# A change to a kernel

A Trainium2 kernel in raw Bass. Each change is traced through the code before it is run; then its result is given, and at the end why.

## The inputs

From the reference program:

~~~python
D_MODEL = 1024
BATCH = 1
SEQ = 256
DEPTH = 2
CHUNK = 64
Q_BLOCK = 128
EPS = 1e-6
SB_HEAD_DIM = 64
SB_WIDTH = D_MODEL // 2
SB_HEADS = SB_WIDTH // SB_HEAD_DIM
CONV_WIDTH = D_MODEL // 2
CONV_KERNEL = 31
EVEN_IN = 3 * SB_WIDTH + 2 * CONV_WIDTH
EVEN_MIX = SB_WIDTH + CONV_WIDTH
DIFF_HEAD_DIM = 64
DIFF_HEADS = D_MODEL // (2 * DIFF_HEAD_DIM)
DIFF_V_DIM = 2 * DIFF_HEAD_DIM
DIFF_QK_WIDTH = DIFF_HEADS * 2 * DIFF_HEAD_DIM
ODD_IN = 2 * DIFF_QK_WIDTH + DIFF_HEADS * DIFF_V_DIM
ODD_MIX = DIFF_HEADS * DIFF_V_DIM
ALIBI_MAX_EXP = 8.0
N_GROUPS = 4
EXPERTS_PER_GROUP = 8
N_EXPERTS = N_GROUPS * EXPERTS_PER_GROUP
TOP_K = 2
D_EXPERT = D_MODEL // 2
MOE_BLOCK = 256
N_EVEN = (DEPTH + 1) // 2
N_ODD = DEPTH // 2
kernel_name = "hybrid_stickbreak_conformer_diffattn_hmoe"
~~~

The reference program's inputs, by name, type and shape:

~~~text
x: float32 [1, 256, 1024]
c: float32 [1, 1024]
w_ada: float32 [2, 1024, 6144]
b_ada: float32 [2, 6144]
mix_norm_g: float32 [2, 1024]
ffn_norm_g: float32 [2, 1024]
even_w_in: float32 [1, 1024, 2560]
conv_b_glu: float32 [1, 1024]
conv_dw: float32 [1, 31, 512]
conv_dw_b: float32 [1, 512]
conv_ln_g: float32 [1, 512]
conv_ln_b: float32 [1, 512]
even_w_out: float32 [1, 1024, 1024]
odd_w_in: float32 [1, 1024, 3072]
qk_norm_q: float32 [1, 64]
qk_norm_k: float32 [1, 64]
lambda_q1: float32 [1, 64]
lambda_k1: float32 [1, 64]
lambda_q2: float32 [1, 64]
lambda_k2: float32 [1, 64]
diff_sub_g: float32 [1, 128]
odd_w_out: float32 [1, 1024, 1024]
moe_w_group: float32 [2, 1024, 4]
moe_b_group: float32 [2, 4]
moe_w_router: float32 [2, 1024, 32]
moe_b_router: float32 [2, 32]
moe_w_gate: float32 [2, 32, 1024, 512]
moe_w_up: float32 [2, 32, 1024, 512]
moe_w_down: float32 [2, 32, 512, 1024]
~~~

## The kernel

This version passes the check below. Parts that the changes do not touch are left out, as marked.

~~~python
import math
from contextlib import ExitStack
import concourse.bass as bass
from concourse import mybir
P = 128
F32 = mybir.dt.float32
BF16 = mybir.dt.bfloat16
I32 = mybir.dt.int32
U32 = mybir.dt.uint32
ALU = mybir.AluOpType
ACT = mybir.ActivationFunctionType
AX = mybir.AxisListType
# ... lines 13 to 17 left out
def build_trunk(nc, x, c, w_ada, b_ada, mix_norm_g, ffn_norm_g, even_w_in, conv_b_glu, conv_dw, conv_dw_b,
# ... lines 19 to 21 left out
    _, S, D = x.shape
    TB = S // P
    KD = D // P
    TAPS, CONV = conv_dw.shape[1:]
    CB = CONV // P
# ... lines 27 to 29 left out
    NH = D // P
    NG = moe_w_group.shape[2]
    NE, _, F = moe_w_gate.shape[1:]
# ... lines 33 to 35 left out
    WIDE = P // SLOT
    EP = NE // WIDE
# ... lines 38 to 42 left out
    HALF = 512
    MOST = 768
    END_BANK = 2
    RING = 4
# ... lines 47 to 52 left out
    with ctx:
        def sb(name, shape, dt=F32):
            return ctx.enter_context(nc.sbuf_tensor(name, shape, dt))
        def sem(name):
            return ctx.enter_context(nc.semaphore(name))
        RINGT = sb("weight_ring", [P, RING, 8 * 1024])
        X = sb("x_tokens", [P, TB, D])
        HT = sb("h_or_mix_T", [P, KD, S])
        GATE = sb("gate_rows", [P, 2, D])
        PART = sb("ada_partials", [P, 4, 256])
        ROWS = PART[:, :, :].rearrange("p g n -> p (g n)")
        SHIFT = sb("shift", [P, 4, KD])
        SCALE = sb("scale", [P, 4, KD])
        GAIN = sb("norm_gain", [P, 4, KD])
        BADA = sb("ada_bias", [P, 12, KD])
        CCOL = sb("cond_cols", [P, 3, KD])
        IDENT = sb("ident", [P, P])
        NEGS = sb("neg_tri_and_one", [P, 2, P])
        NEGTRI, NEGONE = NEGS[:, 0, :], NEGS[:, 1, :]
        ONES = sb("ones", [P, P])
        BEFORE = sb("before", [P, P], BF16)
# ... lines 74 to 104 left out
        U = sb("phase_region", [P, 9984])
        def part_of(at, *shape, dt=F32):
            n = math.prod(shape)
            words = n if dt == F32 else n // 2
            v = U[:, at:at + words]
            if dt != F32:
                v = v.bitcast(dt)
            if len(shape) == 1:
                return v
            names = "abcd"[:len(shape)]
            return v.rearrange(f"p ({' '.join(names)}) -> p {' '.join(names)}", **dict(zip(names, shape)))
        EXTRA = part_of(0, KD * F)
        XN = part_of(4096, TB, KD, P)
        QTe = part_of(0, NPAIR, S)
        KTe = part_of(1024, NPAIR, S)
        Ve = part_of(2048, TB, NPAIR * P)
        CIN = part_of(3072, CB, S + PAD)
        CSQ = part_of(3072, CB, S)
        CACC = part_of(4288, CB, S)
        SPe = part_of(5312, 2, 2, 3 * P)
        PRe = part_of(6848, 2, 2, 3 * P)
        RSTD = part_of(8384, S)
        WRG = part_of(9216, 2, KD, NG)
        WRE = part_of(9280, 2, KD, NE)
        CROW = part_of(6848, 2, P)
        NROW1 = part_of(7104, D)
# ... lines 131 to 137 stand in the diff
        SCo = part_of(6144, 2, 2, 3 * P)
        PRo = part_of(7680, 3 * P)
        PTo = part_of(8064, 3 * P)
        SQo = [part_of(8448, S), part_of(8960, S)]
        RSo = [part_of(8704, S), part_of(9216, S)]
# ... lines 143 to 148 stand in the diff
        TH = part_of(6656, F)
        HIDDEN = PART[:, :, :].rearrange("p g n -> p (g n)").rearrange("p (a k q) -> p a k q", a=2, k=KF)
        HID, HIDT = HIDDEN[:, 0], HIDDEN[:, 1]
        YS = part_of(7168, D)
        EM = part_of(8192, TB, NE)
        SW = part_of(8448, TB, P)
        SWT = part_of(8704, 2, TB, P)
        TMPA = part_of(9216, TB, P)
        TMPB = part_of(9472, TB, P)
        TMPC = part_of(9728, TB, P)
        PS = ctx.enter_context(nc.psum_tensor("psum", [P, 8, 512], F32))
        slab_in = [sem(f"slab_in_{i}") for i in range(RING)]
        rest_in = [sem(f"rest_in_{i}") for i in range(RING)]
# ... lines 162 to 173 left out
        dve_step = sem("dve_step")
        act_step = sem("act_step")
        cond_exp = sem("cond_exp")
        cond_in_place = sem("cond_in_place")
        cond_negated = sem("cond_negated")
        half_summed = sem("half_summed")
# ... lines 180 to 186 stand in the diff
        ada_copied = sem("ada_copied")
        ada_joined = sem("ada_joined")
        gate_spread = sem("gate_spread")
        ada_ready = sem("ada_ready")
# ... lines 191 to 197 left out
        proj_done = sem("proj_done")
# ... lines 199 to 223 left out
        wout_done = sem("wout_done")
        x_mixed = sem("x_mixed")
        qk_squared = sem("qk_squared")
        qk_mean = sem("qk_mean")
        qk_rstd = sem("qk_rstd")
        qk_out = sem("qk_out")
        v_out = sem("v_out")
# ... lines 231 to 262 left out
        last_quarters = sem("last_quarters")
# ... lines 264 to 269 left out
        up_done = sem("up_done")
# ... lines 271 to 280 left out
        x_added = sem("x_added")
        slot_step = sem("slot_step")
        more = [{n: sem(f"more{L}_{n}") for n in ("slabs", "slots", "dve", "gathered", "gate", "tanh", "up", "turned",
# ... lines 284 to 296 stand in the diff
            return COPIED.index(n) + 1
        def ada(n, at):
            if n in WEIGHTED:
                return ("ada", n, at, ada_weighted, WEIGHTED.index(n) + 1)
            return ("ada", n, at, ada_summed, sums_by(n))
# ... lines 302 to 310 stand in the diff
        MID0 = MOE0[0] + 6 * EP
        assert (6 * UNROLL) % RING == 0 and EP % UNROLL == 0
        GROUP = 6 * UNROLL // RING
        ADDS = 4 * (EP + 1) + 1
        SPOT = ([slab[2] for slab in head_slabs] + list(TURNS[0]) * (6 * EP // RING)
                + [slab[2] for slab in mid_slabs] + list(TURNS[1]) * (6 * EP // RING))
# ... lines 317 to 325 stand in the diff
            return RINGT[:, spot, at * KD * F:(at + 1) * KD * F]
        def filled(n, half):
            spot, at = home(n, half)
            return (slab_in, rest_in)[at][spot]
        def landed(n, half):
            return 16 * sum(home(m, h) == home(n, half) for m in range(n + 1) for h in range(2)
                            if (m, h) <= (n, half) and not (m in MOE0 and h == 0))
        def occupant(n):
            return max(m for m in range(n) if SPOT[m] == SPOT[n])
        def slab_index(kind, arg):
            for n, s in enumerate(head_slabs):
                if s[:2] == (kind, arg):
                    return n
            for n, s in enumerate(mid_slabs):
                if s[:2] == (kind, arg):
                    return MID0 + n
# ... lines 342 to 351 left out
        out_srcs = {"even_out": even_w_out[0].rearrange("(k p) n -> p k n", p=P),
                    "odd_out": odd_w_out[0].rearrange("(k p) n -> p k n", p=P)}
# ... lines 354 to 356 left out
        def wide(n, cols=1024):
            return place(n)[:, 0:KD * cols].rearrange("p (k n) -> p k n", k=KD)
# ... lines 359 to 366 left out
        def slab_free(matrix, quads):
            if matrix < 2:
                return (gate_done, up_done)[matrix], quads
            return down_done, quads * 2
        block = ctx.enter_context(nc.Block())
        def overflow_loads(sp, L):
# ... lines 373 to 375 left out
            with sp.If(count > SLOT):
                with sp.Fori(0, ROUNDS) as r:
                    with sp.Fori(0, NE) as q:
                        step = r * NE + q
                        sp.wait_ge(down_done, 2 * EP * (L + 1))
# ... lines 381 to 385 left out
        def _(sp):
            def load_fixed(n, kind, arg, free=None, rest_free=None):
                if kind == "ada":
                    src = ada_src[arg // 6, :, :, (arg % 6) * D:(arg % 6 + 1) * D]
                    dst = wide(n)
                elif kind == "odd_in":
                    src, dst = odd_in_src[:, :, 1024 * arg:1024 * (arg + 1)], wide(n)
                else:
                    src, dst = out_srcs[kind], wide(n)
                first = ADA_FIRST if kind == "ada" else KD // 2
                if free is not None:
                    sp.wait_ge(*free)
                sp.dma_start(dst[:, 0:first], src[:, 0:first]).then_inc(slab_in[SPOT[n]], 16)
                if rest_free is not None:
                    sp.wait_ge(*rest_free)
                sp.dma_start(dst[:, first:KD], src[:, first:KD]).then_inc(rest_in[SPOT[n]], 16)
            def load_half(n, half):
                kind, arg = head_slabs[n][:2]
                if kind == "ada":
                    cols = slice(half * HALF, (half + 1) * HALF)
                    src, dst = ada_src[0, :, :, arg * D + cols.start:arg * D + cols.stop], wide(n)[:, :, cols]
                else:
                    cols = EVEN_COLS[arg]
                    src = even_in_src[half, :, :, cols]
                    dst = wide(n, cols.stop - cols.start)[:, half * KD // 2:(half + 1) * KD // 2]
# ... lines 411 to 413 left out
                sp.dma_start(dst, src).then_inc((slab_in, rest_in)[half][SPOT[n]], 16)
            LAST = 6 * EP - 2
            def load_unit(L, k, half, quad):
                n = MOE0[L] + k
# ... lines 418 to 420 left out
            def load_quarter(L, k, half):
                n = MOE0[L] + k
# ... lines 423 to 426 left out
            def load_last_down(L):
                n, first_expert = MOE0[L] + LAST, (EP - 1) * WIDE
                sp.wait_ge(*slab_free((LAST - RING) % 6 // 2, EP * (L + 1)))
# ... lines 430 to 432 left out
                sp.wait_ge(*slab_free((LAST + 1 - RING) % 6 // 2, EP * (L + 1)))
                for row, cols, arrived in ((2, slice(0, HALF), last_cols_in), (3, slice(0, HALF), last_cols_in),
                                           (2, slice(HALF, D), filled(n + 1, 0)), (3, slice(HALF, MOST), filled(n + 1, 1)),
                                           (3, slice(MOST, D), end_cols_in)):
# ... lines 437 to 439 left out
            def load_experts(L):
                def load_first(k, half):
                    if k < 2:
# ... lines 443 to 458 stand in the diff
                        sp.wait_ge(*freed)
                        sp.dma_start(by_quarter(EXTRA)[:, experts], gate_src[0, :, experts, 0:QUARTER]).then_inc(extra_in, 16)
                else:
                    sp.wait_ge(scores_done, NH)
                    load_first(0, 0)
                if L == 0:
                    sp.wait_ge(out_half, 1)
                    load_first(2, 1)
                    sp.wait_ge(ada_half, 1)
                    load_first(3, 1)
                    sp.wait_ge(wout_done, 4)
                    load_first(3, 0)
# ... lines 471 to 480 stand in the diff
                    load_first(4, 0)
                sp.wait_ge(first_quarters, 3 * L + 1)
# ... lines 483 to 486 left out
                def follow(turn, k):
                    sp.wait_ge(*slab_free(k % 6 // 2, turn * UNROLL + (EP * L + k // 6 + 1)))
                    for half in range(2):
                        load_unit(L, k + RING, half, turn * UNROLL + (k + RING) // 6)
                for k in range(2, 6 * UNROLL):
                    follow(0, k)
                with sp.Fori(0, EP // UNROLL - 2) as i:
                    for k in range(6 * UNROLL):
                        follow(i + 1, k)
                for k in range(6 * UNROLL - RING - 2):
                    follow(EP // UNROLL - 1, k)
                load_last_down(L)
            sp.dma_start(CCOL[:, 0, :], c.rearrange("o (p k) -> p (o k)", k=KD)).then_inc(cond_in, 16)
# ... lines 500 to 503 left out
            with nc.allow_non_contiguous_dma(reason="small vectors"):
                for n in range(3, len(head_slabs)):
                    if n >= RING:
# ... lines 507 to 509 left out
                            load_half(n, half)
                    else:
# ... lines 512 to 523 stand in the diff
            overflow_loads(sp, 1)
            for u in range(4):
                h, t = divmod(u, 2)
                sp.wait_ge(x_added, 2 * ADDS - 4 + u + 1)
                sp.dma_start(out[0, t * P:(t + 1) * P, h * HALF:(h + 1) * HALF],
                             X[:, t, h * HALF:(h + 1) * HALF]).then_inc(out_stored, 16)
            sp.wait_ge(out_stored, 16 * 4)
        @block.gpsimd
        def _(pool):
# ... lines 533 to 538 left out
            for t, v in ((IDENT, 0.0), (NEGTRI, -1.0), (NEGONE, -1.0), (ONES, 1.0), (ALL, 1.0), (BEFORE, 1.0),
# ... lines 540 to 590 left out
        def _(act):
# ... lines 592 to 603 left out
            norms = [(NROW0[0:4, :], as_rows(b_ada[0, 0:2 * D], 4)),
                     (NROW0[4:6, :], as_rows(mix_norm_g[0], 2))]
            tail_norms = [(NROW1[0:2, :], as_rows(b_ada[0, 3 * D:5 * D], 2)), (NROW1[2:3, :], ffn_norm_g[0:1, :]),
                          (NROW1[3:5, :], as_rows(b_ada[1, 0:2 * D], 2)), (NROW1[5:7, :], as_rows(b_ada[1, 3 * D:5 * D], 2)),
                          (NROW1[7:8, :], mix_norm_g[1:2, :]), (NROW1[8:9, :], ffn_norm_g[1:2, :])]
            rows = [(CROW[0:TAPS * CB, 0, :], conv_dw[0].rearrange("t (b c) -> (t b) c", c=P)),
# ... lines 610 to 614 left out
            rows += [(CROW[r:r + 1, 1, h * HD:(h + 1) * HD], v)
                     for r, v in ((21, qk_norm_q), (22, qk_norm_k)) for h in range(2)]
            assert len(rows) == N_ROWS
            a.preload_act_table_set("natural_log_exp_and_others")
            act.wait_ge(cond_negated, 1)
            a.activation(CCOL[:, 1, :], CCOL[:, 1, :], ACT.Exp, scale=-1.0).then_inc(cond_exp, 1)
            def norm_statistics(stage, t):
# ... lines 622 to 625 left out
                link(a.activation(STAT[:, 2 + t:3 + t], STAT[:, t:t + 1], ACT.Ln, scale=1.0 / D, bias=EPSC[:, 0:1]))
                a.activation(STAT[:, 2 + t:3 + t], STAT[:, 2 + t:3 + t], ACT.Exp, scale=-0.5).then_inc(norm_stat, 1)
            def halves_statistics():
                for u in range(4):
                    h, t = divmod(u, 2)
                    act.wait_ge(x_added, ADDS - 4 + u + 1)
                    link(a.activation(XN[:, t, 4 * h:4 * h + 4, :].rearrange("p k q -> p (k q)"), X[:, t, h * HALF:(h + 1) * HALF],
# ... lines 633 to 652 left out
            def modulate(stage, t):
                act.wait_ge(ada_ready, 3 * stage + 2)
# ... lines 655 to 660 left out
            def copy_partials(n):
                act.wait_ge(ada_summed, sums_by(n))
                a.copy(PART[:, PART_SLOT[n], :], PS[:, ADA_BANK[n], 0:256]).then_inc(ada_copied, 1)
# ... lines 664 to 684 left out
            def take_projection(u):
                act.wait_ge(proj_done, u + 1)
# ... lines 687 to 747 left out
            def moe(L):
# ... lines 749 to 759 left out
                if L == 0:
                    act.dma_start(GATE[:, 0, :], b_ada[1, 2 * D:3 * D].partition_broadcast(P)).then_inc(gate_bias_in, 16)
# ... lines 762 to 775 left out
                for part in (2, 3):
                    act.wait_ge(first_gathered, 4 * L + FIRST_ORDER.index(part) + 1)
# ... lines 778 to 781 left out
                def quad(i, j, last=False):
                    n = i * UNROLL + (EP * L + j)
                    act.wait_ge(gate_done, n + 1)
                    a.activation(TH[:, :], PS[:, 0, :], ACT.Tanh, scale=0.5).then_inc(tanh_done, 1)
                    if not last:
                        spread(i * UNROLL + (EP * L + j + 1 - L), (j + 1) % 2)
# ... lines 788 to 791 left out
                with act.Fori(0, EP // UNROLL - 1) as i:
                    for j in range(UNROLL):
                        quad(i, j)
                for j in range(UNROLL):
                    quad(EP // UNROLL - 1, j, last=j == UNROLL - 1)
# ... lines 797 to 810 left out
            act.dma_start(GATE[:, 1, :], b_ada[1, 5 * D:6 * D].partition_broadcast(P)).then_inc(gate_bias_in, 16)
# ... lines 812 to 823 left out
            def take_values(n):
                act.wait_ge(proj_done, 18 + 16 + n + 1)
                half, t = divmod(n, 2)
                a.copy(Vo[:, t, half * HALF:(half + 1) * HALF], PS[:, 6 if n != 1 else 7, :]).then_inc(v_out, 1)
            for u in range(18):
                if u < 16:
                    act.wait_ge(proj_done, 18 + u + 1)
# ... lines 831 to 833 left out
                if 1 <= u <= 16:
# ... lines 835 to 839 left out
                    a.activation(RSo[w % 2][:, :], RSo[w % 2][:, :], ACT.Exp, scale=-0.5).then_inc(qk_rstd, 1)
# ... lines 841 to 864 left out
        def _(dve):
# ... lines 866 to 872 left out
            v.tensor_scalar(CCOL[:, 1, :], CCOL[:, 0, :], SIGMOID_FLOOR, None, ALU.max).then_inc(cond_negated, 1)
            dve.wait_ge(cond_exp, 1)
            link(v.tensor_scalar(CCOL[:, 1, :], CCOL[:, 1, :], 1.0, None, ALU.add))
            link(v.reciprocal(CCOL[:, 2, :], CCOL[:, 1, :]))
            link(v.tensor_tensor(CCOL[:, 1, :], CCOL[:, 0, :], CCOL[:, 2, :], ALU.mult))
            v.tensor_copy(CREP[:, :, :], CCOL[:, 1, :].unsqueeze(2).broadcast_to([P, KD, 32])).then_inc(cond_in_place, 1)
            def take_modulation(n):
                L, j = divmod(n, 6)
                st = 2 * L + j // 3
                if j % 3 < 2:
                    if n in COPIED:
# ... lines 884 to 894 stand in the diff
                if j in (0, 3):
                    v.tensor_tensor(SHIFT[:, st, :], SHIFT[:, st, :], BADA[:, n, :], ALU.add).then_inc(ada_ready, 1)
                elif j in (1, 4):
                    link(v.tensor_tensor(SCALE[:, st, :], SCALE[:, st, :], BADA[:, n, :], ALU.add))
                    v.scalar_tensor_tensor(out=SCALE[:, st, :], in0=SCALE[:, st, :], scalar=1.0, in1=GAIN[:, st, :],
                                           op0=ALU.add, op1=ALU.mult).then_inc(ada_ready, 1)
                else:
                    if n in WEIGHTED:
                        dve.wait_ge(rows_summed, WEIGHTED.index(n) + 1)
                    else:
                        dve.wait_ge(ada_joined, {5: 1}[n])
                    row = GATE[:, j // 3, :]
                    if L == 0:
                        dve.wait_ge(vectors_in, 16 * N_VECTORS)
                    else:
                        dve.wait_ge(gate_bias_in, 32)
                    link(v.tensor_tensor(row[:, 0:HALF], PS[:, 6, :], row[:, 0:HALF], ALU.add))
                    v.tensor_tensor(row[:, HALF:D], PS[:, JOIN_BANK[n], :], row[:, HALF:D], ALU.add).then_inc(ada_ready, 1)
# ... lines 913 to 920 left out
            def take_half(n, half):
# ... lines 922 to 926 left out
                picked, dst = PICK[:, 0:KD // 2, :], (SHIFT, SCALE)[n][:, 0, ks]
                link(v.tensor_tensor(picked.rearrange("p k q -> p q k"),
                                     PS[:, ADA_BANK[n], half * P:(half + 1) * P].rearrange("p (q k) -> p q k", k=KD // 2),
                                     OWN[:, :].unsqueeze(2).broadcast_to([P, 32, KD // 2]), ALU.mult))
                link(v.tensor_reduce(dst, picked, AX.X, ALU.add))
# ... lines 932 to 935 left out
                if half:
                    ins.then_inc(ada_ready, 1)
                else:
                    link(ins)
            def modulate(stage, t):
                if stage:
                    dve.wait_ge(ada_ready, 3 * stage + 2)
# ... lines 943 to 948 left out
            def add_mixed(L, t, halves=range(2)):
                dve.wait_ge(ada_ready, 9 if L else 3)
                for h in halves:
                    u = 2 * t + h
                    dve.wait_ge(wout_done, 4 * L + u + 1)
                    y = PS[:, mixed_banks[L][u], :]
                    link(v.tensor_tensor(y, y, GATE[:, 0, h * HALF:(h + 1) * HALF], ALU.mult))
                    xs = X[:, t, h * HALF:(h + 1) * HALF]
# ... lines 957 to 983 left out
            for b in range(CB):
                dve.wait_ge(proj_done, b + 1)
                v.tensor_scalar(CIN[:, b, PAD:PAD + S], PS[:, b, 0:S], CV2[:, b:b + 1], None,
                                ALU.add).then_inc(glu_out, 1)
            for b in range(CB):
                dve.wait_ge(proj_done, CB + b + 1)
# ... lines 990 to 1025 left out
            v.tensor_tensor(GATE[:, 0, :], GROW, GATE[:, 0, :], ALU.add).then_inc(ada_ready, 1)
# ... lines 1027 to 1084 left out
            def moe(L):
                stage = 2 * L + 1
                for t in range(TB):
                    add_mixed(L, t, range(2) if t == 0 else range(1, 2))
                    if t == 0:
                        dve.wait_ge(router_packed, 2)
                        dve.wait_ge(ada_ready, 3 * stage + 2)
# ... lines 1092 to 1173 left out
                for part in (1, 0):
                    dve.wait_ge(first_gathered, 4 * L + FIRST_ORDER.index(part) + 1)
# ... lines 1176 to 1180 left out
                dve.wait_ge(ada_ready, 6 * (L + 1))
# ... lines 1182 to 1184 left out
                def quad(i, j, last=False):
# ... lines 1186 to 1203 left out
                    add_combined(i * (4 * UNROLL) + (4 * (EP + 1) * L + 4 * j))
                    dve.wait_ge(t1_done, n + 1)
                    dve.wait_ge(up_done, n + 1)
# ... lines 1207 to 1210 left out
                    if not last:
                        spread(i * UNROLL + (EP * L + j + 1 - L), (j + 1) % 2)
# ... lines 1213 to 1215 left out
                    for h in range(2):
                        dve.wait_ge(down_done, n * 2 + (h + 1))
                        v.tensor_tensor(YS[:, h * HALF:(h + 1) * HALF], PS[:, 6 + h, :],
                                        GATE[:, 1, h * HALF:(h + 1) * HALF], ALU.mult).then_inc(y_ready, 1)
                def finish_columns(n):
                    done = 4 * (EP + 1) * L + 4 * EP
# ... lines 1222 to 1226 left out
                    most, end = slice(HALF, MOST), slice(MOST, D)
                    dve.wait_ge(down_done, n * 2 + 1)
                    scale_cols(6, slice(0, HALF)).then_inc(y_ready, 1)
# ... lines 1230 to 1241 left out
                with dve.Fori(0, EP // UNROLL - 1) as i:
                    for j in range(UNROLL):
                        quad(i, j)
                for j in range(UNROLL):
                    quad(EP // UNROLL - 1, j, last=j == UNROLL - 1)
# ... lines 1247 to 1249 left out
                with dve.If(count > SLOT):
                    v.tensor_scalar(RANK[:, :, :], RANK[:, :, :], float(SLOT2 - SLOT), None, ALU.add).then_inc(m["dve"], 1)
                    with dve.Fori(0, ROUNDS) as r:
# ... lines 1253 to 1260 left out
                        with dve.Fori(0, NE) as q:
# ... lines 1262 to 1293 left out
                            for h in range(2):
                                v.tensor_tensor(YS[:, h * HALF:(h + 1) * HALF], PS[:, 6 + h, :],
                                                GATE[:, 1, h * HALF:(h + 1) * HALF], ALU.mult).then_inc(m["dve"], 1)
                            for u in range(4):
                                t, h = divmod(u, 2)
                                dve.wait_ge(m["combined"], step * 4 + (u + 1))
                                xs = X[:, t, h * HALF:(h + 1) * HALF]
# ... lines 1301 to 1307 stand in the diff
                modulate(2, t)
            dve.wait_ge(lam_exp, 1)
            link(v.tensor_tensor(LAM[:, 4:5], LAM[:, 3:4], LAM[:, 2:3], ALU.subtract))
# ... lines 1311 to 1351 stand in the diff
                if h >= 2:
                    dve.wait_ge(diff_ready, 2 * (h - 1))
                for cc in range(2):
# ... lines 1355 to 1361 left out
            def head_out(h):
                dve.wait_ge(o_rstd, h + 1)
                if h == 0:
                    dve.wait_ge(first_tile_read, 1)
# ... lines 1366 to 1374 stand in the diff
                link(v.reciprocal(st[:, 12:16], st[:, 8:12]))
                v.tensor_scalar(st[:, 16:18], st[:, 14:16], LAM[:, 5:6], None, ALU.mult)
                if h >= 1:
# ... lines 1378 to 1380 left out
                    ins = v.tensor_scalar(SCo[:, h % 2, 0, at], SCo[:, h % 2, 0, at], st[:, 12 + t:13 + t], None, ALU.mult)
                link(ins)
                for t in range(TB):
# ... lines 1384 to 1398 stand in the diff
        def _(pe):
            def mm(out_, lhsT, rhs, first, last, **kw):
                return pe.matmul(out_, lhsT, rhs, start=first, stop=last, **kw)
# ... lines 1402 to 1404 left out
            def slab_ready(n):
                pe.wait_ge(slab_in[SPOT[n]], landed(n, 0))
            def rest_ready(n):
                pe.wait_ge(rest_in[SPOT[n]], landed(n, 1))
            def modulation_sums(n, lo=0, hi=KD):
# ... lines 1410 to 1427 stand in the diff
                elif hi == KD // 2:
                    ins.then_inc(ada_half, 1)
# ... lines 1430 to 1437 left out
            def half_sums(n, half):
                if half:
                    rest_ready(n)
                else:
                    slab_ready(n)
                    if n == 0:
                        pe.wait_ge(cond_in_place, 1)
                for k in range(KD):
                    for g in range(4):
                        at = half * HALF + g * P
                        ins = mm(PS[32 * g:32 * g + 32, ADA_BANK[n], half * P:(half + 1) * P], CREP[:, k, :],
                                 wide(n)[:, k, at:at + P], k == 0, k == KD - 1, skip_group_check=True)
# ... lines 1450 to 1461 stand in the diff
                pe.wait_ge(ada_copied, copies_by(n))
                for g in range(4):
                    bank, at = (6, JOIN_BANK[n])[g // 2], 256 * (g % 2)
                    ins = mm(PS[:, bank, at:at + 256], IDENT[:, 32 * g:32 * g + 1].broadcast_to([P, P]), PART[:, PART_SLOT[n], :],
# ... lines 1466 to 1492 left out
            def project(bank, w, cols, t, first_of=None):
                for k in range(KD):
                    if first_of is not None and k == KD // 2:
                        rest_ready(first_of)
                    ins = mm(PS[:, bank, :], HT[:, k, t * P:(t + 1) * P], w[:, k, cols:cols + HALF], k == 0, k == KD - 1)
                return ins
            mixed = {}
            def mix_out(L, u, blocks):
                t, h = divmod(u, 2)
                slab = slab_index(("even_out", "odd_out")[L], 0)
# ... lines 1503 to 1511 stand in the diff
                             not done, len(done) == KD - 1, skip_group_check=True)
                    done.add(k)
                    if u == 3 and k == KD // 2 - 1:
                        ins.then_inc(out_half, 1)
                if len(done) == KD:
                    ins.then_inc(wout_done, 1)
# ... lines 1518 to 1525 left out
            glu = slab_index("even_in", 0)
            def project_glu(units, half):
                for u in units:
# ... lines 1529 to 1535 left out
                    for tokens in (slice(0, P), slice(P, S)) if u == 0 else (slice(0, S),):
                        pe.wait_ge((h_dve, h_act)[half], tokens.stop // P)
                        for k in range(half * KD // 2, (half + 1) * KD // 2):
                            ins = mm(PS[:, bank, at + tokens.start:at + tokens.stop], wide(glu)[:, k, u * P:(u + 1) * P],
                                     HT[:, k, tokens], k == 0 and at + tokens.start == 0, k == KD - 1, skip_group_check=True)
                    if half == 1:
                        ins.then_inc(proj_done, 1)
# ... lines 1543 to 1553 left out
            for u in range(8, 18):
                s = slab_index("even_in", 1 if u < 10 else 2)
# ... lines 1556 to 1563 left out
                if u < 10:
                    ins = project(u % 4, wide(s, ATTN), 0, u - 8, first_of)
                else:
                    ins = project_T(u % 4, wide(s), (u - 10) * P, first_of)
                ins.then_inc(proj_done, 1)
                if u in (9, 12):
                    modulation_sums({9: 2, 12: 6}[u])
# ... lines 1571 to 1602 left out
            modulation_sums(3)
            modulation_sums(7, 0, 3)
            def channel_sum(at):
                return mm(PS[:, 6, at:at + S], ONES[:, :], RSTD[:, :], True, True, skip_group_check=True)
            tails(0)
            tails(1)
            modulation_sums(7, 3, KD)
# ... lines 1610 to 1613 left out
            modulation_sums(4)
# ... lines 1615 to 1626 left out
            pe.wait_ge(ada_ready, 5)
# ... lines 1628 to 1640 left out
            def moe(L):
# ... lines 1642 to 1737 left out
                def narrow_last(slabs, later):
                    y, added = 2 * (EP + 1) * (L + 1), ADDS * (L + 1) - 4
                    def rows(row, w, bank, cols):
# ... lines 1741 to 1755 left out
                    ins.then_inc(last_quarters, 1)
                    pe.wait_ge(last_cols_in, 32 * (L + 1))
                    rows(2, of_row(2), 6, left)
                    rows(3, of_row(3), 6, left).then_inc(down_done, 1)
                    pe.wait_ge(filled(slabs[1], 0), later + landed(slabs[1], 0))
                    rows(2, of_row(2), 7, most)
                    rows(2, of_row(2), END_BANK, end).then_inc(last_quarters, 1)
# ... lines 1763 to 1766 left out
                    rows(3, of_row(3), 7, most).then_inc(cols_done, 1)
# ... lines 1768 to 1771 left out
                    rows(3, of_row(3), END_BANK, end).then_inc(down_done, 1)
# ... lines 1773 to 1797 left out
                def combine(buf, done, y, units=range(4)):
                    for u in units:
# ... lines 1800 to 1804 left out
                        mm(PS[:, 4 + t, :], SWT[:, buf, t, :], YS[:, h * HALF:(h + 1) * HALF], True, True).then_inc(combined, 1)
# ... lines 1806 to 1810 left out
                pe.wait_ge(slots_built, 2 * (EP * L + 1))
                def quad(i, j, first=False, last=False):
                    n = i * UNROLL + (EP * L + j)
                    adds = i * (4 * UNROLL) + (ADDS * L + 1 + 4 * j)
                    def slabs(matrix):
                        return [MOE0[L] + 6 * j + 2 * matrix + half for half in range(2)]
                    later = i * (16 * GROUP)
                    if first:
                        widen_first(slabs(0), XT[:, j % 2], 4 * EP * L)
                    else:
                        pe.wait_ge(xt_dve, i * (4 * UNROLL) + 4 * (EP * L + j + 1))
                        pe.wait_ge(xt_act, i * (4 * UNROLL) + 4 * (EP * L + j + 1))
                        widen(0, slabs(0), later, XT[:, j % 2], gate_done)
                    y = i * (2 * UNROLL) + 2 * ((EP + 1) * L + j + 1)
                    if first:
                        widen(1, slabs(1), later, XT[:, j % 2], up_done)
                    pe.wait_ge(y_ready, y - 1)
                    pe.wait_ge(x_added, adds)
                    pe.wait_ge(ada_ready, 6 * (L + 1))
                    combine((j + 1) % 2, adds, y)
                    if not first:
                        widen(1, slabs(1), later, XT[:, j % 2], up_done)
                    if not last:
                        pe.wait_ge(slots_built, i * (2 * UNROLL) + 2 * (EP * L + j + 2))
# ... lines 1835 to 1848 left out
                with pe.Fori(0, EP // UNROLL - 2) as i:
                    for j in range(UNROLL):
                        quad(i + 1, j)
                for j in range(UNROLL):
                    quad(EP // UNROLL - 1, j, last=j == UNROLL - 1)
# ... lines 1854 to 1856 left out
                with pe.If(count > SLOT):
                    pe.wait_ge(x_added, ADDS * (L + 1))
                    with pe.Fori(0, ROUNDS) as r:
                        with pe.Fori(0, NE) as q:
# ... lines 1861 to 1875 left out
                            for u in range(4):
                                t, h = divmod(u, 2)
                                mm(PS[:, u, :], SWT[:, 0, t, :], YS[:, h * HALF:(h + 1) * HALF],
# ... lines 1879 to 1885 left out
            def head_sums(u):
                pe.wait_ge(qk_squared, u + 1)
                if u >= 2:
                    pe.wait_ge(qk_rstd, u - 1)
# ... lines 1890 to 1901 left out
            def project_values(n, tiles):
                s = slab_index("odd_in", 2)
                half, t = divmod(n, 2)
# ... lines 1905 to 1911 stand in the diff
                    ins = mm(PS[:, 6 if n != 1 else 7, :], HT[:, k, t * P:(t + 1) * P], wide(s)[:, k, half * HALF:(half + 1) * HALF],
                             k == 0, k == KD - 1, skip_group_check=True)
                    if n == 3 and k == 0:
                        ins.then_inc(first_tile_read, 1)
                if tiles[-1] == KD - 1:
                    ins.then_inc(proj_done, 1)
            FORE, AFT = range(KD // 2), range(KD // 2, KD)
            for u in range(16):
                s = slab_index("odd_in", 0 if u < 8 else 1)
                if u in (0, 8):
                    slab_ready(s)
# ... lines 1923 to 1930 stand in the diff
                            pe.wait_ge(h_act, 2 * 2 + TB)
                        project_T(w, wide(s), w * P, None, range(KD // 2))
                    rest_ready(s)
                if u < 4:
                    ins = project_T(u, wide(s), u * P, None, range(KD // 2, KD))
                else:
                    ins = project_T(u % 4, wide(s), (u % 8) * P, first_of)
                ins.then_inc(proj_done, 1)
                if u:
                    head_sums(u - 1)
            project_values(0, FORE)
# ... lines 1942 to 1952 stand in the diff
                mm(PS[:, 7, 0:S], ONES[:, :], SQo[0][:, :], True, True, skip_group_check=True).then_inc(o_mean, 1)
            early = {3: (range(0, 2), range(0, 2)), 4: (range(2, 3), range(2, 3)),
                     5: (range(3, 4), range(3, 4), range(0, 2)), 6: (range(4, 5), range(4, 5), range(2, 3)),
                     7: (range(5, 6), range(5, 6), range(3, 4))}
            for h in range(NH):
# ... lines 1958 to 1968 left out
                    project_values(2, AFT)
                if h == 1:
# ... lines 1971 to 1979 stand in the diff
                            pe.wait_ge(o_out, blocks.stop)
                            mix_out(1, u, blocks)
                pe.wait_ge(diffT_ready, h + 1)
                if h:
                    pe.wait_ge(o_out, h)
                else:
                    pe.wait_ge(v_out, 2)
                if h == NH // 2:
                    pe.wait_ge(v_out, 4)
# ... lines 1989 to 2021 left out
~~~

## The check

Each version is built for the chip and then run in the instruction-level simulator with its race detector on. The run must end, and the outputs must be finite and agree with the reference within bounds. A version can fail by a data race, a semaphore race, a deadlock, NaN or inf, wrong values, a read of memory that it has not written, or a refusal by the build. The simulator fills memory that was never written with NaN and refuses most reads of bytes that still belong to an earlier tile.

## Change 1, to the kernel above

~~~diff
--- before.py
+++ after.py
@@ -131,7 +131,7 @@
         GROW = part_of(7104, D)
         NROW0 = part_of(8128, HALF)
         CREP = part_of(8640, KD, 32)
-        CREP1 = NEGS[:, :, :].rearrange("p a (k n) -> p (a k) n", n=32)
+        ROWS_OF = {8: part_of(6144, D), 9: part_of(7168, D), 10: part_of(6144, D), 11: ROWS}
         QTo = part_of(0, NH, S)
         KTo = part_of(2048, NH, S)
         Vo = part_of(4096, TB, D)
@@ -143,6 +143,7 @@
         BIAS = part_of(9216, 2, 3 * P)
         STo = ONEHOT[:, 0, :, :]
         PICK = part_of(8960, KD, 32)
+        PICK1 = part_of(8192, KD, 32)
         XT = HT[:, :, :].rearrange("p k s -> p (k s)").rearrange("p (a k q) -> p a k q", a=2, k=KD)
         SG = part_of(6144, 2, TB, P)
         WRS = part_of(6656, KD, NL)
@@ -180,7 +181,6 @@
         value_cols_in = sem("value_cols_in")
         ada_summed = sem("ada_summed")
         ada_weighted = sem("ada_weighted")
-        half_weighted = sem("half_weighted")
         rows_summed = sem("rows_summed")
         weight_step = sem("weight_step")
         first_tile_read = sem("first_tile_read")
@@ -284,13 +284,12 @@
                                                    "copied", "down", "combined", "added")} for L in range(2)]
         out_stored = sem("out_stored")
         fills = {0: 3, 1: 4}
-        ADA_ORDER = (0, 1, 2, 6, 3, 7, 4, 5, 10)
-        WEIGHTED = (8, 9, 11)
-        ADA_BANK = (4, 5, 4, 5, 5, 3, 5, 4, 7, 4, 6, 5)
+        ADA_ORDER = (0, 1, 2, 6, 3, 7, 4, 5)
+        WEIGHTED = (8, 9, 10, 11)
+        ADA_BANK = (4, 5, 4, 5, 5, 3, 5, 4, 7, 6, 4, 5)
         JOIN_BANK = {5: 4, 8: 7, 11: 5}
         COPIED = (6, 7, 5)
         PART_SLOT = {6: 2, 7: 3, 5: 1}
-        ADA_HEAD = ADA_ORDER[:8]
         def sums_by(n):
             return ADA_ORDER.index(n) + 1
         def copies_by(n):
@@ -302,9 +301,9 @@
         head_slabs = [ada(0, 0), ada(1, 1), ("even_in", 0, 2, proj_done, 8), ("even_in", 1, 3, proj_done, 10),
                       ("even_in", 2, 0, proj_done, 18), ada(2, 1), ada(6, 2), ada(3, 3),
                       ada(7, 1), ada(4, 2), ("even_out", 0, 0, wout_done, 4), ada(5, 3)]
-        mid_slabs = [("odd_in", 0, 1, proj_done, 26), ("odd_in", 1, 2, proj_done, 34), ("odd_in", 2, 0, proj_done, 38),
-                     ada(8, 3), ada(9, 1), ("odd_out", 0, 3, wout_done, 8), ada(10, 2), ada(11, 0)]
-        TURNS = [(1, 2, 0, 3), (1, 2, 0, 3)]
+        mid_slabs = [("odd_in", 0, 1, proj_done, 26), ada(8, 2), ("odd_in", 1, 0, proj_done, 34),
+                     ("odd_in", 2, 3, proj_done, 38), ada(9, 2), ada(10, 1), ada(11, 2), ("odd_out", 0, 1, wout_done, 8)]
+        TURNS = [(1, 2, 0, 3), (0, 2, 3, 1)]
         ATTN = NPAIR * P
         EVEN_COLS = (slice(3 * ATTN, 3 * ATTN + 2 * CONV), slice(2 * ATTN, 3 * ATTN), slice(0, 2 * ATTN))
         MOE0 = [len(head_slabs), len(head_slabs) + 6 * EP + len(mid_slabs)]
@@ -317,9 +316,9 @@
         def place(n):
             return RINGT[:, SPOT[n], :]
         def home(n, half):
-            for start in MOE0:
+            for start, turns in zip(MOE0, TURNS):
                 if start <= n < start + 6 * EP:
-                    return (SPOT[n], 0) if half else (SPOT[n - 1] if n > start else TURNS[0][RING - 1], 1)
+                    return (SPOT[n], 0) if half else (SPOT[n - 1] if n > start else turns[RING - 1], 1)
             return SPOT[n], half
         def region(n, half):
             spot, at = home(n, half)
@@ -443,16 +442,13 @@
                         load_quarter(L, k, half)
                     else:
                         load_unit(L, k, half, 0)
-                for k in range(2):
+                for k in range(2 + L):
                     if L == 0:
                         sp.wait_ge(*head_slabs[occupant(MOE0[0] + k)][3:])
                     else:
                         sp.wait_ge(*mid_slabs[occupant(MOE0[1] + k) - MID0][3:])
                     load_first(k, 1)
                     load_first(k + 1, 0)
-                    if L and k == 0:
-                        sp.wait_ge(proj_done, 38)
-                        load_fixed(MID0 + len(mid_slabs) - 1, *mid_slabs[-1][:2])
                 if L == 0:
                     for experts, freed in ((slice(0, 2), (z_ready, NPAIR)), (slice(2, 3), (pv_done, NPAIR)),
                                            (slice(3, 4), (conv_out, 1))):
@@ -471,10 +467,6 @@
                     sp.wait_ge(ada_summed, sums_by(5))
                     load_first(4, 0)
                 else:
-                    sp.wait_ge(half_weighted, 1)
-                    load_first(2, 1)
-                    sp.wait_ge(ada_weighted, 3)
-                    load_first(3, 0)
                     sp.wait_ge(out_half, 2)
                     load_first(3, 1)
                     sp.wait_ge(wout_done, 8)
@@ -512,12 +504,12 @@
                         load_fixed(n, *head_slabs[n][:2])
             load_experts(0)
             overflow_loads(sp, 0)
-            for n in range(len(mid_slabs) - 1):
+            for n in range(len(mid_slabs)):
                 m = occupant(MID0 + n)
                 if m >= MID0:
                     frees = (mid_slabs[m - MID0][3:], None)
                 else:
-                    frees = (((up_done, EP), None), ((up_done, EP), (last_quarters, 1)),
+                    frees = (((up_done, EP), None), ((last_quarters, 1), None),
                              ((last_quarters, 1), (last_quarters, 2)), ((down_done, 2 * EP), None))[n]
                 load_fixed(MID0 + n, *mid_slabs[n][:2], *frees)
             load_experts(1)
@@ -884,11 +876,11 @@
                         dve.wait_ge(ada_copied, copies_by(n))
                         sums, picked = PART[:, PART_SLOT[n], :], PART[:, 0, :].rearrange("p (k q) -> p k q", k=KD)
                     else:
-                        if n == 9:
-                            dve.wait_ge(rows_summed, 2)
+                        if n in WEIGHTED:
+                            dve.wait_ge(rows_summed, WEIGHTED.index(n) + 1)
                         else:
                             dve.wait_ge(ada_summed, sums_by(n))
-                        sums, picked = PS[:, ADA_BANK[n], 0:256], PICK
+                        sums, picked = PS[:, ADA_BANK[n], 0:256], PICK if n < 6 else PICK1
                     link(v.tensor_tensor(picked.rearrange("p k q -> p q k"), sums.rearrange("p (q k) -> p q k", k=KD),
                                          OWN[:, :].unsqueeze(2).broadcast_to([P, 32, KD]), ALU.mult))
                     link(v.tensor_reduce((SHIFT, SCALE)[j % 3][:, st, :], picked, AX.X, ALU.add))
@@ -1301,7 +1293,6 @@
                                 v.tensor_tensor(xs, PS[:, u, :], xs, ALU.add).then_inc(m["added"], 1)
                     dve.wait_ge(m["added"], 4 * NE * ROUNDS)
             moe(0)
-            v.tensor_copy(CREP1[:, :, :], CCOL[:, 1, :].unsqueeze(2).broadcast_to([P, KD, 32])).then_inc(cond_in_place, 1)
             for t in range(TB):
                 normalise(2, t)
             for t in range(TB):
@@ -1311,41 +1302,37 @@
             link(v.tensor_scalar(LAM[:, 5:6], LAM[:, 4:5], -LAM0, None, ALU.add))
             weighed = [0]
             def weigh(n, lo, hi):
-                s = slab_index("ada", n)
+                s, rows = slab_index("ada", n), ROWS_OF[n]
                 for k in range(lo, hi):
                     if k == 0:
                         dve.wait_ge(slab_in[SPOT[s]], landed(s, 0))
-                        if n != 8:
-                            dve.wait_ge(rows_summed, WEIGHTED.index(n))
-                        ins = v.tensor_scalar(ROWS, wide(s)[:, k, :], CCOL[:, 1, k:k + 1], None, ALU.mult)
+                        if n == 10:
+                            dve.wait_ge(rows_summed, 1)
+                        ins = v.tensor_scalar(rows, wide(s)[:, k, :], CCOL[:, 1, k:k + 1], None, ALU.mult)
                     else:
                         if k == ADA_FIRST:
                             dve.wait_ge(rest_in[SPOT[s]], landed(s, 1))
-                        if (n, k) == (11, KD // 2):
-                            dve.wait_ge(half_weighted, 1)
-                        else:
-                            dve.wait_ge(weight_step, weighed[0])
-                        ins = v.scalar_tensor_tensor(out=ROWS, in0=wide(s)[:, k, :], scalar=CCOL[:, 1, k:k + 1], in1=ROWS,
+                        dve.wait_ge(weight_step, weighed[0])
+                        ins = v.scalar_tensor_tensor(out=rows, in0=wide(s)[:, k, :], scalar=CCOL[:, 1, k:k + 1], in1=rows,
                                                      op0=ALU.mult, op1=ALU.add)
-                    if (n, k) == (11, KD // 2 - 1):
-                        ins.then_inc(half_weighted, 1)
-                    elif k < KD - 1:
+                    if k < KD - 1:
                         weighed[0] += 1
                         ins.then_inc(weight_step, 1)
                     else:
                         ins.then_inc(ada_weighted, 1)
+            weigh(8, 0, 5)
+            behind_unit = {0: (8, 5, 6), 1: (8, 6, 7), 2: (8, 7, 8), 7: (9, 0, 2), 8: (9, 2, 4), 9: (9, 4, 6), 10: (9, 6, 8),
+                           11: (10, 0, 1), 12: (10, 1, 2), 13: (10, 2, 4), 14: (10, 4, 6), 15: (10, 6, 8)}
             for u in range(16):
                 dve.wait_ge(qk_rstd, u + 1)
                 dst, gain = (QTo, CV2[:, 24:25]) if u < 8 else (KTo, CV2[:, 22:23])
                 v.scalar_tensor_tensor(out=dst[:, u % 8, :], in0=PS[:, u % 4, 0:S], scalar=gain, in1=RSo[u % 2][:, :],
                                        op0=ALU.mult, op1=ALU.mult).then_inc(qk_out, 1)
-                if 8 <= u < 12:
-                    weigh(8, 2 * (u - 8), 2 * (u - 7))
-                if u == 13:
-                    take_modulation(8)
-                if u > 13:
-                    weigh(9, 2 * (u - 14), 2 * (u - 13))
-            weigh(9, 4, KD)
+                if u in (6, 12):
+                    take_modulation({6: 8, 12: 9}[u])
+                if u in behind_unit:
+                    weigh(*behind_unit[u])
+            weigh(11, 0, 5)
             def biased(h):
                 dve.wait_ge(scores_done, h + 1)
                 dve.wait_ge(head_bias, h + 1)
@@ -1366,9 +1353,9 @@
                 v.scalar_tensor_tensor(out=HT[:, h, :], in0=PS[:, 3, 0:S], scalar=CV2[:, 23:24], in1=RSo[0][:, :],
                                        op0=ALU.mult, op1=ALU.mult).then_inc(o_out, 1)
             biased(0)
+            weigh(11, 5, KD)
             biased(1)
-            take_modulation(9)
-            behind_head = {5: (0, 1), 6: (1, 3), 7: (3, 4)}
+            take_modulation(10)
             for h in range(NH):
                 dve.wait_ge(scores_exp, 4 * (h + 1))
                 st = STo[:, h % 2, :]
@@ -1384,15 +1371,10 @@
                     at = slice(t * P, (1 + 2 * t) * P)
                     v.scalar_tensor_tensor(out=PRo[:, at], in0=SCo[:, h % 2, 1, at], scalar=st[:, 16 + t:17 + t],
                                            in1=SCo[:, h % 2, 0, at], op0=ALU.mult, op1=ALU.add).then_inc(diff_ready, 1)
-                if h in behind_head:
-                    weigh(11, *behind_head[h])
                 if h + 2 < NH:
                     biased(h + 2)
                 if h:
                     head_out(h - 1)
-                if h == 3:
-                    take_modulation(10)
-            weigh(11, KD // 2, KD)
             head_out(NH - 1)
             moe(1)
         @block.tensor
@@ -1410,18 +1392,15 @@
                 s = slab_index("ada", n)
                 if lo == 0:
                     slab_ready(s)
-                    if n == 10:
-                        pe.wait_ge(cond_in_place, 2)
                     if n in (3, 5):
                         pe.wait_ge(ada_copied, copies_by({3: 6, 5: 7}[n]))
                     elif n > 1:
-                        pe.wait_ge(ada_ready, {2: 1, 6: 2, 7: 3, 4: 4, 10: 10}[n])
-                cond = CREP if n in ADA_HEAD else CREP1
+                        pe.wait_ge(ada_ready, {2: 1, 6: 2, 7: 3, 4: 4}[n])
                 for k in range(lo, hi):
                     if k == ADA_FIRST:
                         rest_ready(s)
                     for g in range(4):
-                        ins = mm(PS[32 * g:32 * g + 32, ADA_BANK[n], 0:256], cond[:, k, :], wide(s)[:, k, 256 * g:256 * g + 256],
+                        ins = mm(PS[32 * g:32 * g + 32, ADA_BANK[n], 0:256], CREP[:, k, :], wide(s)[:, k, 256 * g:256 * g + 256],
                                  k == 0, k == KD - 1, skip_group_check=True)
                 if hi == KD:
                     ins.then_inc(ada_summed, 1)
@@ -1450,12 +1429,13 @@
                 ins.then_inc(ada_summed if half else half_summed, 1)
             def add_rows(n):
                 pe.wait_ge(ada_weighted, WEIGHTED.index(n) + 1)
+                rows = ROWS_OF[n]
                 if n in (8, 11):
                     for half in range(2):
-                        ins = mm(PS[:, (6, JOIN_BANK[n])[half], :], ONES[:, :], ROWS[:, half * HALF:(half + 1) * HALF], True, True)
+                        ins = mm(PS[:, (6, JOIN_BANK[n])[half], :], ONES[:, :], rows[:, half * HALF:(half + 1) * HALF], True, True)
                 else:
                     for g in range(4):
-                        ins = mm(PS[32 * g:32 * g + 32, ADA_BANK[n], 0:256], ONES[:, 0:32], ROWS[:, 256 * g:256 * g + 256],
+                        ins = mm(PS[32 * g:32 * g + 32, ADA_BANK[n], 0:256], ONES[:, 0:32], rows[:, 256 * g:256 * g + 256],
                                  True, True, skip_group_check=True)
                 ins.then_inc(rows_summed, 1)
             def gate_join(n):
@@ -1503,9 +1483,9 @@
                 if (L, 0) not in mixed:
                     slab_ready(slab)
                     rest_ready(slab)
-                    pe.wait_ge(ada_ready, (3, 10)[L])
+                    pe.wait_ge(ada_ready, (3, 11)[L])
                 if (L, u) == (1, 2) and (L, u) not in mixed:
-                    pe.wait_ge(ada_ready, 11)
+                    pe.wait_ge(v_out, 4)
                 done = mixed.setdefault((L, u), set())
                 for k in blocks:
                     ins = mm(PS[:, mixed_banks[L][u], :], HT[:, k, t * P:(t + 1) * P], wide(slab)[:, k, h * HALF:(h + 1) * HALF],
@@ -1905,7 +1885,7 @@
                 if n == 0:
                     slab_ready(s)
                     rest_ready(s)
-                    pe.wait_ge(ada_ready, 9)
+                    pe.wait_ge(ada_ready, 10)
                 if n > 1 and tiles[0] == 0:
                     pe.wait_ge(v_out, (1, 3)[n - 2])
                 for k in tiles:
@@ -1923,8 +1903,11 @@
                 if u >= 4:
                     pe.wait_ge(qk_out, u - 3)
                 first_of = s if u == 8 else None
-                if u == 14:
+                if u == 5:
                     add_rows(8)
+                if u == 12:
+                    pe.wait_ge(ada_ready, 9)
+                    add_rows(9)
                 if u == 0:
                     for w in (0, 2, 1, 3):
                         if w == 1:
@@ -1942,11 +1925,11 @@
             head_sums(15)
             project_values(0, AFT)
             project_values(1, FORE)
+            pe.wait_ge(qk_rstd, 16)
+            add_rows(10)
             scores(0)
             project_values(1, AFT)
             scores(1)
-            pe.wait_ge(qk_rstd, 16)
-            add_rows(9)
             project_values(2, FORE)
             def head_mean(h):
                 pe.wait_ge(o_squared, h + 1)
@@ -1971,9 +1954,6 @@
                     project_values(3, FORE)
                 if h == 2:
                     project_values(3, AFT)
-                if h == 3:
-                    pe.wait_ge(v_out, 4)
-                    modulation_sums(10)
                 if h in early:
                     for u, blocks in enumerate(early[h]):
                         if blocks:
~~~

### Trace

1. Diff in order.
- `ROWS_OF` replaces `CREP1`: 8 and 10 at U words 6144..7168, 9 at 7168..8192, 11 in `PART`. `PICK1` is 8192..8448.
- `half_weighted` goes. 10 leaves `ADA_ORDER` and joins `WEIGHTED`. `ADA_BANK` of 9 becomes 6, of 10 becomes 4.
- `mid_slabs` is reordered, `TURNS[1] = (0, 2, 3, 1)`, and `home` takes its turn's last spot.
- `load_experts(1)` loops three times, and the mid loop loads all eight slabs with a new free table.
- `take_modulation` waits `rows_summed` for weighted n. The second `cond_in_place` increment goes.
- `weigh` uses `rows` and a new schedule (`behind_unit`).
- PE: `add_rows(8)` at u=5, `add_rows(9)` at u=12, `add_rows(10)` before `scores(0)`; `modulation_sums(10)` goes; three waits are renumbered.

2. Names. The printed uses of `CREP1`, `half_weighted` and `ADA_HEAD` are all deleted; unprinted lines cannot be checked. With 10 gone, `modulation_sums` runs only for n up to 7, so `CREP` suffices, and n==0 waits `cond_in_place` 1, which is still incremented.

3. Ring occupancy after layer 0. `TURNS[0]` ends on spots 1, 2, 0, 3 for the last four slabs. By `home`, half 1 of slab n sits in the first half of its spot, and half 0 sits in the second half of the previous spot. With `LAST = 6 * EP - 2`, spot 1 holds up data, spot 2 up plus the first half of down, spot 0 the rest of down.
Could ada 8 be loaded into spot 2 too early? Both parts now follow `(last_quarters, 1)`, where only the rest did before; the first piece of an ada slab is `ADA_FIRST` rows, which may cross the half. PE's up matmuls precede that increment, and the Trainium skill's TensorE page says matmuls start and complete in program order. Spot 0 keeps waits 1 and 2, spot 3 keeps `down_done`. Not early.

4. Later mid loads.
- n=4 (ada 9, spot 2) waits `ada_weighted` 1.
- n=5 (ada 10, spot 1) waits `proj_done` 26, the end of u=7, the last unit of `odd_in` 0.
- n=6 (ada 11, spot 2) waits `ada_weighted` 2.
- n=7 (odd_out, spot 1) waits `ada_weighted` 3.
The increments 1 to 4 follow order 8, 9, 10, 11, equal to `WEIGHTED.index(n)+1`. DVE waits both `landed` halves before each final row, so no increment of a spot's semaphore is outstanding when it is reused.

5. Layer 1 experts.
- k=0: spot 0, occupant `odd_in` 1, `proj_done` 34; loads (0,1) and (1,0) into that spot.
- k=1: spot 2, occupant ada 11, `ada_weighted` 4; (1,1) and (2,0).
- k=2: spot 3, occupant `odd_in` 2, `proj_done` 38; (2,1) and (3,0).
Then `out_half` 2 frees spot 1's first half for (3,1), and `wout_done` 8 the second for (4,0). `filled` and `landed` go through `home`, whose wrapped spot is now `turns[RING - 1]`. That agrees on every trip; `SPOT` repeats `TURNS[1]`, and the assertion `(6 * UNROLL) % RING == 0` keeps the rotation in loops.

6. Can the u loop lock? At PE u=5, `add_rows(8)` needs `ada_weighted` 1, given by DVE behind unit 2. That needs `qk_rstd` 3, from `head_sums(2)` issued at PE u=3 and ACT's trip 3, which needs projection 3. All precede.
DVE u=6 needs `rows_summed` 1, already issued at u=5.
PE u=12 needs `ada_ready` 9 (DVE u=6) and `ada_weighted` 2 (DVE u=10). The latter needs `qk_rstd` 11, from `head_sums(10)` at PE u=11. Slab 9 needed only `ada_weighted` 1.
DVE u=12 needs `rows_summed` 2 and `qk_rstd` 13; PE u=13 needs `qk_out` 10, already out. u=15 needs `qk_out` 12, which DVE gives at u=11 before its `weigh(10, 0, 1)`.

7. After the loop. `project_values(0, ...)` needs `ada_ready` 10, from DVE u=12. `add_rows(10)` needs `ada_weighted` 3 from u=15, whose `qk_rstd` 16 follows `head_sums(15)`, issued earlier. `weigh(11, 0, 5)` needs slab 11, whose load waits only `ada_weighted` 2. `biased(0)` needs `scores(0)`, after `add_rows(10)`, which needs nothing of weigh 11. No cycle.

8. `ada_ready` totals. Layer 0 gives 6, then 6 and 7 make 8; 8, 9, 10 make 9, 10, 11. `add_mixed(1)` asks 9, `moe(1)` at stage 3 asks 11, the gate asks 12. The call that takes 11 is not printed, but its printed wait becomes `rows_summed` 4, right if its unprinted `add_rows(11)` stays fourth.

9. U words. Does row buffer 8 strike SG, TH or YS of `moe(0)`? DVE starts `weigh(8, 0, 5)` after `moe(0)`, having waited for the downs and combines, which make the last reads of YS and follow those of SG and TH. XN ends at 6144, so the transposes do not overlap.
Rows 10 overwrite rows 8 after `dve.wait_ge(rows_summed, 1)` for n==10. Rows 9 at 7168 have their own words.
SCo covers 6144..7680, under rows 10 and part of 9. Its first write is in `biased(0)` after `scores_done` 1; PE issued `add_rows(10)` earlier and completes in order. PRo (7680..8064) follows `take_modulation(9)`, hence rows 9's read.
`PICK` at 8960 would have hit `SQo[1]`; `PICK1` ends at 8448, where `SQo[0]` starts. It meets PTo (8064..8448), but `take_modulation(10)` precedes the first `diff_ready`, on which PTo's data depend.

10. `PART` now serves only 11. Could it still carry a layer 0 value? HIDDEN's last reads are down matmuls whose `down_done` DVE waited for. Dropping the `rows_summed` wait at 11's start is sound since 8 to 10 no longer write there. For k>0, `weight_step` equals `weighed[0]`, because each k<7 increments both, so each row's read-after-write is fenced.

11. PSUM. `add_rows(8)` writes banks 6 and 7 at u=5. Earlier contents are `moe(0)` outputs, consumed before DVE weighs; HT is complete by then, so transposes are read. `head_sums` banks are left out; it waits `qk_rstd` u-1, a two-deep reuse, and units project into banks 0 to 3.
`add_rows(9)` reuses bank 6 after `ada_ready` 9, the read of 8. `project_values(0)` takes bank 6 after `ada_ready` 10; value 1's bank 7 is covered by the same.
`add_rows(10)` uses bank 4 after `qk_rstd` 16. The scores banks are unprinted; the earlier code put bank 4 right after `scores(1)` with the same wait, and its DVE read remains ahead of the head loop.

12. The removed PE block at h==3 carried `v_out` 4. `mix_out` for (1,2) now waits it itself, before its first matmul at h=5, as bank 6 was last written by value 3. (1,0) now waits `ada_ready` 11, after bank 4's read. `mixed_banks` is unprinted, but those waits match banks 4 and 6. h=4 retains its own `v_out` 4.

13. Arithmetic. `take_modulation(10)` now gets `ONES[:, 0:32]` times the weighted rows in four quadrants, each its own start, the same form as 9, with `OWN` picking. A float32 reordering only. GATE biases: n=8 at u=6 waits `gate_bias_in` 32, and ACT starts both DMAs before its unit loop.

14. Weighing: no fault is found. The riskiest access is rows 10 under SCo, closed by PE issuing `add_rows(10)` ahead of `scores(0)`, and next the bank 6 reuse, closed by `pe.wait_ge(ada_ready, 9)`. Doubt remains in unprinted bank tables. The version is forecast to pass.

Verdict before the run: it passes the check (chance of passing: 82 in 100).

### Result

The version passed the check. It also gave the right result on a Trainium2 chip.

## Why change 1 passed

A near version failed with a data race:

~~~text
RaceCondition: Single-core race (core 0)
WRITE(phase_region) without proper synchronization with prior op READ(phase_region) which is PE instruction #1838, but this WRITE is only synchronized with PE instructions through #1829.
Prior Instruction I-5225 :  PE Matmult wait:S[qk_rstd]>=12 out=[dt.float32@psum_set+2560:[[4096, 128], [1, 256]]] in=[dt.float32@phase_region_set+8960:[[9984, 128], [1, 256]], dt.float32@head_sum_set:[[128, 128], [1, 128]]] start_tensor_calc=True stop_tensor_calc=True tile_size=(128, 128) tile_position=(0, 0)  update:S[qk_mean]++1
[cut]
~~~

From that version to this one:

~~~diff
--- before.py
+++ after.py
@@ -144,4 +144,5 @@
         STo = ONEHOT[:, 0, :, :]
         PICK = part_of(8960, KD, 32)
+        PICK1 = part_of(8192, KD, 32)
         XT = HT[:, :, :].rearrange("p k s -> p (k s)").rearrange("p (a k q) -> p a k q", a=2, k=KD)
         SG = part_of(6144, 2, TB, P)
@@ -880,5 +881,5 @@
                         else:
                             dve.wait_ge(ada_summed, sums_by(n))
-                        sums, picked = PS[:, ADA_BANK[n], 0:256], PICK
+                        sums, picked = PS[:, ADA_BANK[n], 0:256], PICK if n < 6 else PICK1
                     link(v.tensor_tensor(picked.rearrange("p k q -> p q k"), sums.rearrange("p (q k) -> p q k", k=KD),
                                          OWN[:, :].unsqueeze(2).broadcast_to([P, 32, KD]), ALU.mult))
~~~

The tightest place is the scratch for `take_modulation(9)`, which now runs on Vector at u=12, while query/key heads are still being summed. `PICK` spans words 8960..9216, exactly `SQo[1]`. At that point Vector has waited for `qk_rstd` 13, which proves `head_sums(12)` finished, and for `rows_summed` 2, which PE issues earlier still. `head_sums(13)`, recognisable by its wait `qk_rstd` 12, may still be reading the odd buffer.

The near version's message names that read: the matmul with `wait:S[qk_rstd]>=12` and input `phase_region_set+8960`, PE instruction #1838, while the write was ordered only through #1829. The writing instruction is cut off, but the two versions differ only in the scratch of `take_modulation(9)` and `take_modulation(10)`, and the latter stands behind `scores_done` 2, after every head sum; so the write is the `picked` product of `take_modulation(9)`.

This version selects `PICK if n < 6 else PICK1`, and `PICK1` is words 8192..8448. It starts where rows 9 end and ends where `SQo[0]` begins. It does cross `PTo` (8064..8448), but `take_modulation(10)` precedes the head loop and every `diff_ready`. In the kernel before the change, `take_modulation(9)` stood after `biased(1)`, behind `scores_done` 2; PE issues all head sums before those scores and completes matmuls in order.

The deciding rule, from code and message: reused words need an ordering with every prior read. The chip run was also right.

The trace in hindsight. The forecast was right. Step 9 decided it: `PICK` "would have hit `SQo[1]`", with `PICK1` ending at 8448, and the near version's run confirms that hazard.

Step 3, "spot 0 the rest of down", is false: by `home`, the last slab's half 1 belongs to spot 3. Step 1's "three waits are renumbered" miscounts: two are, and the third becomes a wait on `v_out` 4, as step 12 says.

The recounts in steps 6, 8 and 9 hold: `ada_ready` 8 to 11, `qk_out` 10 and 12, and the word ranges. Steps 8, 11 and 12 leaned on left-out lines (the position of `add_rows(11)`, the scores and `mixed_banks` banks); the passing run found no conflict there.

To carry over. When a call that uses a fixed scratch view is moved earlier, compare that view's word range with every buffer live at its new position, and check that the waits held there cover the newest read, not only the one just finished.
